# A change to a kernel

A Trainium2 kernel in raw Bass for eight cores. Each change is traced through the code before it is run; then its result is given, and at the end why.

## The inputs

From the reference program:

~~~python
D_MODEL = 2048
BATCH = 1
SEQ = 256
DEPTH = 1
D_MIX = D_MODEL
D_CONV = D_MIX // 2
CONV_GROUPS = 16
CONV_WIDTH = 3
D_MLSTM = D_MIX - D_CONV
MLSTM_HEADS = 4
MLSTM_HEAD_DIM = D_MLSTM // MLSTM_HEADS
MLSTM_CHUNK = 64
N_KEYS = 128
N_EXPERTS = N_KEYS * N_KEYS
PEER_HEADS = 8
PEER_TOPK = 16
D_KEY = 256
PEER_BLOCK = 128
EPS = 1e-6
D_IN_PROJ = 3 * D_CONV + 4 * D_MLSTM + 2 * MLSTM_HEADS
kernel_name = "hymba_conv_mlstm_peer_layer"
_drawn_inputs = setup_inputs
def setup_inputs(seed: int = 0) -> dict:
    key = jax.random.key(seed)
    ks = jax.random.split(key, 16)
    f32 = jnp.float32
    nrm = lambda k, shape, s: jax.random.normal(k, shape, f32) * s
    x = jax.random.normal(ks[0], (BATCH, SEQ, D_MODEL), f32)
    norm_mix_g = 1.0 + nrm(ks[1], (DEPTH, D_MODEL), 0.02)
    w_in = nrm(ks[2], (DEPTH, D_MODEL, D_IN_PROJ), D_MODEL ** -0.5)
    b_igate = nrm(ks[3], (DEPTH, MLSTM_HEADS), 0.1)
    b_fgate = jnp.linspace(3.0, 6.0, MLSTM_HEADS, dtype=f32)[None, :] + nrm(ks[4], (DEPTH, MLSTM_HEADS), 0.1)
    conv_w = nrm(ks[5], (DEPTH, CONV_WIDTH, D_CONV), CONV_WIDTH ** -0.5)
    mlstm_norm_g = 1.0 + nrm(ks[6], (DEPTH, D_MLSTM), 0.02)
    w_out = nrm(ks[7], (DEPTH, D_MIX, D_MODEL), D_MIX ** -0.5)
    norm_ffn_g = 1.0 + nrm(ks[8], (DEPTH, D_MODEL), 0.02)
    w_query = nrm(ks[9], (DEPTH, D_MODEL, PEER_HEADS * D_KEY), D_MODEL ** -0.5)
    sub_keys_1 = nrm(ks[10], (DEPTH, N_KEYS, D_KEY // 2), (D_KEY // 2) ** -0.5)
    sub_keys_2 = nrm(ks[11], (DEPTH, N_KEYS, D_KEY // 2), (D_KEY // 2) ** -0.5)
    expert_u = nrm(ks[12], (DEPTH, N_EXPERTS, D_MODEL), D_MODEL ** -0.5)
    expert_v = nrm(ks[13], (DEPTH, N_EXPERTS, D_MODEL), PEER_HEADS ** -0.5)
    norm_final_g = 1.0 + nrm(ks[14], (D_MODEL,), 0.02)
    return {"x": x, "norm_mix_g": norm_mix_g, "w_in": w_in, "b_igate": b_igate,
            "b_fgate": b_fgate, "conv_w": conv_w, "mlstm_norm_g": mlstm_norm_g,
            "w_out": w_out, "norm_ffn_g": norm_ffn_g, "w_query": w_query,
            "sub_keys_1": sub_keys_1, "sub_keys_2": sub_keys_2, "expert_u": expert_u,
            "expert_v": expert_v, "norm_final_g": norm_final_g}
def setup_inputs(seed=0):
    import zlib
    import numpy as np
    out = dict(_drawn_inputs(seed))
    spreads = {}
    factors = {'b_igate': 200.0, 'mlstm_norm_g': 11.384, 'norm_final_g': 21.516, 'norm_ffn_g': 11.915}
    for name, (base, spread) in spreads.items():
        noise = np.random.default_rng([zlib.crc32(name.encode()), seed]).standard_normal(out[name].shape)
        drawn = base * np.exp(spread * noise) if base else spread * noise
        out[name] = __import__('jax').numpy.asarray(drawn.astype(out[name].dtype))
    for name, factor in factors.items():
        out[name] = (out[name] * factor).astype(out[name].dtype)
    return out
~~~

## The kernel

This version passes the check below. Parts that the changes do not touch are left out, as marked.

~~~python
from contextlib import ExitStack
import concourse.bass as bass
from concourse import mybir
ALU = mybir.AluOpType
ACT = mybir.ActivationFunctionType
AX_X = mybir.AxisListType.X
F32 = mybir.dt.float32
U32 = mybir.dt.uint32
P = 128
CORES = 8
EPS = 1e-6
LOWEST = -3.4028234663852886e38
FAR = 1e30
EXP_FLOOR = -200.0
T, D = 256, 2048
OWN = T // CORES
C = D // P
UC = C // 2
NH, DH = 4, 256
DC, DM = 1024, 1024
NK, DK = 128, 128
PH, TOPK = 8, 16
HALF = TOPK // 2
BLOCK = D // 4
UW = 2048
MATRICES = (("q", 8), ("k", 8), ("cx", 8), ("cc", 8), ("v", 8), ("cb", 8), ("o", 8), ("out", 16),
            ("query0", 8), ("query1", 8))
FIRST = {}
WEIGHT_TILES = 0
for _name, _n in MATRICES:
    FIRST[_name] = WEIGHT_TILES
    WEIGHT_TILES += _n
SLOTS = 16
IN_FLIGHT = 5
SHARES = 4
NAMED_BANKS = (4, 7, 5, 6)
COUNT_BANK = 6
SPREAD_BANKS = (5, 7)
SMALL = {}
SMALL_W = 0
for _name, _n in (("g_mix", C), ("gate_w", C * 2 * NH), ("b_i", 1), ("b_f", 1), ("start", 1), ("causal", OWN),
                  ("same_token", P), ("taps", 3 * DC // P), ("g_ml", DM // P), ("keys", 2 * NK)):
    SMALL[_name] = slice(SMALL_W, SMALL_W + _n)
    SMALL_W += _n
def hybrid_layer(nc, x, small, gains, weights, expert_u, expert_v, out):
    with ExitStack() as ctx:
        def sb(name, shape, dt=F32):
            return ctx.enter_context(nc.sbuf_tensor(name, shape, dt))
        def sem(name):
            return ctx.enter_context(nc.semaphore(name))
        ring = sb("ring", [P, SLOTS, UW])
        x_nat = sb("x_nat", [P, 2, D])
        xnT = sb("xnT", [P, C, T])
        work = sb("work", [P, 2 * D])
        gate_w = work[:, :].rearrange("p (g k m) -> p g k m", g=2, m=P)
        G = work[:, 0:D]
        GT = work[:, D:2 * D].rearrange("p (k m) -> p k m", m=P)
        sxT = sb("sxT", [P, C, P])
        smalls = sb("smalls", [P, SMALL_W])
# ... lines 60 to 71 left out
        Z, E, LF, F_SUM, A, ONES, VALID = (rows[:, i, :] for i in range(7))
        SEEN_BIAS = rows[:, 3, :]
# ... lines 74 to 87 left out
        X_SQ, X_MS, X_ROOT, X_INV, X_TMP = (col(2 * i, 2) for i in range(5))
        M_MAX, F_OWN, M_T, LIMIT, NQ, DEN = (col(10 + i) for i in range(6))
        SQ, MS, ROOT, INV, TMP, WARM, EPS_COL, TOKEN_AHEAD = (col(16 + i) for i in range(8))
        area = x_nat[:, :, :].rearrange("p a d -> p (a d)")
        taken = [0]
        def after_window(words):
            taken[0] += words
            assert taken[0] <= 2 * D
            return area[:, taken[0] - words:taken[0]]
        pairs = lambda n: after_window(2 * n).rearrange("p (s n) -> p s n", s=2)
        scores, left = pairs(NK), pairs(T)
        cand = after_window(T)
        top_v, top_i, top_f = pairs(TOPK), pairs(TOPK).bitcast(U32), pairs(TOPK)
        best_v, best_i = after_window(TOPK), after_window(TOPK).bitcast(U32)
        half_i, half_f, found = pairs(TOPK).bitcast(U32), pairs(TOPK), pairs(TOPK)
        match = after_window(2 * TOPK * TOPK).rearrange("p (s k a) -> p s k a", s=2, a=TOPK)
        idx_f = pairs(TOPK)
        gate, dots, acts = pairs(TOPK), pairs(TOPK), pairs(TOPK)
        total = after_window(2)
        spread = after_window(2 * TOPK * OWN).rearrange("p (g k t) -> p g k t", g=2, t=OWN)
        idx, v_idx = sb("idx", [P, 2, TOPK], U32), sb("v_idx", [P, 2, TOPK], U32)
        unused, sharers, kept = after_window(TOPK), after_window(TOPK), after_window(TOPK)
        own_spot, count = after_window(TOPK), after_window(TOPK * OWN)
        beyond = pairs(TOPK)
        per_share = lambda: after_window(SHARES * TOPK).rearrange("p (r k) -> p r k", k=TOPK)
        four = lambda n: after_window(n * SHARES).rearrange("p (i r) -> p i r", r=SHARES)
        spot_i, spot_f, key, top_key = after_window(TOPK).bitcast(U32), after_window(TOPK), after_window(TOPK), after_window(HALF)
        share_key, share_i, share_acts, share = four(1), four(3).bitcast(U32), per_share(), four(1)
        alone, share_f, same_key = ([after_window(TOPK) for _ in range(3)], [four(3) for _ in range(3)],
                                    [per_share() for _ in range(3)])
        turned = sxT[:, :, :].rearrange("p k m -> p (k m)")
        named = (turned, work[:, D - TOPK:2 * D - TOPK])
        own_names, named_or_own = work[:, 2 * D - TOPK:2 * D], work[:, D - TOPK:2 * D]
        to_column = [t.rearrange("p (r n) -> p r n", r=SHARES) for t in (turned, work[:, D:2 * D], turned)]
        to_row = [rows[:, 2 * i:2 * i + 2, :].rearrange("p a t -> p (a t)").rearrange("p (r m) -> p r m", m=P)
                  for i in range(2)] + [mixT[:, :, :].rearrange("p c t -> p (c t)").rearrange("p (r m) -> p r m", m=P)]
        products = [xnT[:, i * UC:(i + 1) * UC, :].rearrange("p k t -> p (k t)") for i in range(2)]
        ps = ctx.enter_context(nc.psum_tensor("ps", [P, 8, 512], F32))
        flat = ps[:, :, :].rearrange("p b n -> p (b n)")
        chunks = flat.rearrange("p (k t) -> p k t", t=T)
        x_rep = flat[:, 0:D]
        gathered = [sem(f"gathered{s}") for s in range(SLOTS)]
        landed = [sem(f"landed{s}") for s in range(SLOTS)]
        x_landed = [sem(f"x_landed{a}") for a in range(2)]
        small_landed, gains_landed, out_stored = sem("small_landed"), sem("gains_landed"), sem("out_stored")
        rest_stored = sem("rest_stored")
        constants, own_taken, own_copied = sem("constants"), sem("own_taken"), sem("own_copied")
        gains_spread, gains_copied = sem("gains_spread"), sem("gains_copied")
        tile_used, dotted, summed = sem("tile_used"), sem("dotted"), sem("summed")
        dve_step, warm = sem("dve_step"), sem("warm")
        x_squared, x_mean, x_root, x_inv, xs_dve, xs_act = (
            sem("x_squared"), sem("x_mean"), sem("x_root"), sem("x_inv"), sem("xs_dve"), sem("xs_act"))
        x_turned, xnT_dve, xnT_act = sem("x_turned"), sem("xnT_dve"), sem("xnT_act")
        gate_w_ready, gates_done, gate_act, gate_dve = (
            sem("gate_w_ready"), sem("gates_done"), sem("gate_act"), sem("gate_dve"))
        q_copied, q_turned, qT_ready = sem("q_copied"), sem("q_turned"), sem("qT_ready")
        G_copied, G_turned, GT_ready, S_done, sw_ready, sw_turned, swT_ready = (
            sem("G_copied"), sem("G_turned"), sem("GT_ready"), sem("S_done"), sem("sw_ready"),
            sem("sw_turned"), sem("swT_ready"))
        sx_done, sxT_ready, h_ready, h_squared, h_mean, h_root = (
            sem("sx_done"), sem("sxT_ready"), sem("h_ready"), sem("h_squared"), sem("h_mean"),
            sem("h_root"))
        cx_copied, u_ready, u_turned, uT_ready = (
            sem("cx_copied"), sem("u_ready"), sem("u_turned"), sem("uT_ready"))
        cb_copied, cb_turned, conv_ready = (
            sem("cb_copied"), sem("cb_turned"), sem("conv_ready"))
        o_ready, ml_ready, ml_turned, mix_ready = (
            sem("o_ready"), sem("ml_ready"), sem("ml_turned"), sem("mix_ready"))
        x1_ready, squared, sum_done, root_done, xn2_ready, xn2_turned, xn2T_ready, rep_done = (
            sem("x1_ready"), sem("squared"), sem("sum_done"), sem("root_done"),
            sem("xn2_ready"), sem("xn2_turned"), sem("xn2T_ready"), sem("rep_done"))
        s_done, s_copied, soft_in, soft_out, idx_ready, acts_ready, v_idx_ready, spread_ready = (
            sem("s_done"), sem("s_copied"), sem("soft_in"), sem("soft_out"), sem("idx_ready"), sem("acts_ready"),
            sem("v_idx_ready"), sem("spread_ready"))
        idx_named, names_copied, shares_found, routes_ready, shares_ready, main_ready, mixed = (
            sem("idx_named"), sem("names_copied"), sem("shares_found"), sem("routes_ready"), sem("shares_ready"),
            sem("main_ready"), sem("mixed"))
        spots_known, counted, beyond_ready, apart_ready = (
            sem("spots_known"), sem("counted"), sem("beyond_ready"), sem("apart_ready"))
        y_sum_done, y_root_done, out_ready = (
            sem("y_sum_done"), sem("y_root_done"), sem("out_ready"))
        def slot(n):
            return n % SLOTS
        def wait_landed(eng, n):
            if n < WEIGHT_TILES:
                eng.wait_ge(landed[slot(n)], 16 * (n // SLOTS + 1))
            else:
                eng.wait_ge(gathered[slot(n)], 16 * ((n - WEIGHT_TILES) // SLOTS + 1))
        def u_tile(g, k):
            return WEIGHT_TILES + TOPK * g + k
        def v_tile(g, k):
            return u_tile(g, k) + 2 * TOPK
        def last_of(name):
            return FIRST[name] + dict(MATRICES)[name]
        def free_slot(eng, n):
            before = n - SLOTS
            if before < 0:
                return
            if before < WEIGHT_TILES:
                eng.wait_ge(tile_used, before + 1)
                return
            m = before - WEIGHT_TILES
            if m < 2 * TOPK:
                eng.wait_ge(dotted, m + 1)
            else:
                eng.wait_ge(summed, m - 2 * TOPK + 1)
        with nc.Block() as block:
            @block.sync
            def _(sp):
                for a in range(2):
                    sp.dma_start(x_nat[:, a, :], x[a * P:(a + 1) * P, :]).then_inc(x_landed[a], 16)
                for n in range(WEIGHT_TILES):
                    free_slot(sp, n)
                    sp.dma_start(ring[:, slot(n), :], weights[n]).then_inc(landed[slot(n)], 16)
                sp.wait_ge(out_ready, 1)
                sp.dma_start(out[:, 0:T], x1[:, 0:T]).then_inc(out_stored, 16)
                sp.wait_ge(out_stored, 16)
                sp.wait_ge(rest_stored, 16)
            @block.gpsimd
            def _(pool):
                pool.memset(ident, 0.0).then_inc(constants, 1)
                pool.iota(place[:, :], [[1, T]], base=0, channel_multiplier=0,
                          allow_small_or_imprecise_dtypes=True).then_inc(constants, 1)
                pool.wait_ge(constants, 2)
                pool.affine_select(out=ident, in_=ident, compare_op=ALU.not_equal, fill=1.0, base=0,
                                   pattern=[[-1, P]], channel_multiplier=1).then_inc(constants, 1)
                pool.wait_ge(small_landed, 16)
                for g in range(2):
                    src = part("gate_w").rearrange("p (k n) -> p k n", k=C)[:, :, g * NH:(g + 1) * NH]
                    nc.gpsimd.tensor_copy(gate_w[:, g, :, :].rearrange("p k (h t) -> p k h t", h=NH),
                                          src.unsqueeze(3).broadcast_to([P, C, NH, OWN])).then_inc(gate_w_ready, 1)
                pool.wait_ge(sx_done, 4)
                pool.iota(own_spot, [[P, TOPK]], base=P, channel_multiplier=1,
                          allow_small_or_imprecise_dtypes=True).then_inc(spots_known, 1)
                pool.iota(count, [[1, TOPK * OWN]], base=0, channel_multiplier=0,
                          allow_small_or_imprecise_dtypes=True).then_inc(spots_known, 1)
                for g in range(2):
                    for k in range(TOPK):
                        if k % HALF == 0:
                            pool.wait_ge(idx_ready, 2 * g + k // HALF + 1)
                        n = u_tile(g, k)
                        free_slot(pool, n)
                        if g == 0 and k >= IN_FLIGHT:
                            wait_landed(pool, u_tile(0, k - IN_FLIGHT))
                        pool.indirect_dma_start(
                            ring[:, slot(n), :], None, expert_u,
                            bass.IndirectOffsetOnAxis(ap=idx[:, g, k:k + 1], axis=0))\
                            .then_inc(gathered[slot(n)], 16)
                for g in range(2):
                    pool.wait_ge(v_idx_ready, g + 1)
                    for k in range(TOPK):
                        n = v_tile(g, k)
                        free_slot(pool, n)
                        pool.indirect_dma_start(
                            ring[:, slot(n), :], None, expert_v,
                            bass.IndirectOffsetOnAxis(ap=v_idx[:, g, k:k + 1], axis=0),
                            bounds_check=NK * NK - 1, oob_is_err=False).then_inc(gathered[slot(n)], 16)
            @block.tensor
            def _(pe):
                def weight_tile(n):
                    wait_landed(pe, n)
                    return ring[:, slot(n), :]
                def project(name, lhs, groups, bank):
                    rows_of, width = P // groups, 1024 // groups
                    for i in range(8):
                        w = weight_tile(FIRST[name] + i)
                        for kk in range(2):
                            k = 2 * i + kk
                            for g in range(groups):
                                last = nc.tensor.matmul(
                                    ps[g * rows_of:(g + 1) * rows_of, bank, 0:width], lhs(k, g),
                                    w[:, kk * 1024 + g * width:kk * 1024 + (g + 1) * width],
                                    start=k == 0, stop=k == C - 1)
                        last.then_inc(tile_used, 1)
                own = lambda k, g: xnT[:, k, T - OWN:T]
                own_and_before = lambda k, g: xnT[:, k, T - 64:T]
                pe.wait_ge(constants, 3)
                pe.wait_ge(x_landed[1], 16)
# ... lines 266 to 278 left out
                for g in range(2):
                    for k in range(C):
                        if g == 0 and k % 2 == 0:
                            pe.wait_ge((xnT_dve, xnT_act)[k // 2 % 2], k // 4 * 2 + 2)
                        last = nc.tensor.matmul(ps[:, 0, g * T:(g + 1) * T], gate_w[:, g, k, :], xnT[:, k, :],
                                                start=k == 0, stop=k == C - 1)
                    last.then_inc(gates_done, 1)
# ... lines 286 to 295 left out
                def turn_G(j):
                    pe.wait_ge(G_copied, j + 1)
                    if j >= 2:
                        pe.wait_ge(GT_ready, j - 1)
                    for c in range(4):
                        last = nc.tensor.transpose(ps[:, 2 + j % 2, c * P:(c + 1) * P],
                                                   G[:, j * BLOCK + c * P:j * BLOCK + (c + 1) * P], ident)
                    last.then_inc(G_turned, 1)
# ... lines 304 to 316 left out
                for k in range(C):
                    if k % 4 == 0:
                        pe.wait_ge(GT_ready, k // 4 + 1)
                    last = nc.tensor.matmul(ps[:, 1, 0:T], GT[:, k, :], xnT[:, k, :], start=k == 0, stop=k == C - 1)
                last.then_inc(S_done, 1)
                project("cx", own_and_before, 2, 2)
# ... lines 323 to 368 left out
                for b in range(4):
                    last = nc.tensor.matmul(ps[:, b, :], same_token[b * OWN:(b + 1) * OWN, :],
                                            xn2[b * OWN:(b + 1) * OWN, :], start=True, stop=True)
                last.then_inc(rep_done, 1)
                def name_quarter(g, i):
                    pe.wait_ge(idx_ready, 2 * g + i // 2 + 1)
                    if g == 1:
                        pe.wait_ge(names_copied, i + 1)
                    for k in range(4):
                        last = nc.tensor.matmul(ps[:, NAMED_BANKS[i], k * P:(k + 1) * P],
                                                idx_f[:, g, 4 * i + k:4 * i + k + 1].broadcast_to([P, P]), ident,
                                                start=True, stop=True)
                    last.then_inc(idx_named, 1)
# ... lines 382 to 400 left out
                def main_part(g, start, stop):
                    pe.wait_ge(main_ready, g + 1)
                    return nc.tensor.matmul(ps[:, SPREAD_BANKS[g], :], ident,
                                            spread[:, g, :, :].rearrange("p k t -> p (k t)"), start=start, stop=stop,
                                            skip_group_check=True)
                def shared_part(i, start, stop):
                    pe.wait_ge(shares_ready, i + 1)
                    for r in range(SHARES):
                        last = nc.tensor.matmul(ps[:, SPREAD_BANKS[(i + 1) // 2], :], to_row[i][:, r, :], to_column[i][:, r, :],
                                                start=start and r == 0, stop=stop and r == SHARES - 1,
                                                skip_group_check=True)
                    return last
                def count_sharers(i, start, stop):
                    pe.wait_ge(routes_ready, i + 1)
                    for r in range(SHARES):
                        last = nc.tensor.matmul(ps[:, COUNT_BANK, :], to_row[i][:, r, :], to_column[i][:, r, :],
                                                start=start and r == 0, stop=stop and r == SHARES - 1,
                                                skip_group_check=True)
                    last.then_inc(counted, 1)
# ... lines 420 to 427 left out
                for g in range(2):
                    pe.wait_ge(spread_ready, g + 1)
                    for k in range(TOPK):
                        if g == 0 and k == HALF:
                            shared_part(2, False, False)
                            main_part(1, False, True).then_inc(mixed, 1)
                        v = weight_tile(v_tile(g, k))
                        for b in range(4):
                            last = nc.tensor.matmul(ps[b * OWN:(b + 1) * OWN, 4, :], spread[:, g, k, :],
                                                    v[:, b * BLOCK:(b + 1) * BLOCK], start=False,
                                                    stop=g == 1 and k == TOPK - 1, skip_group_check=True)
                        last.then_inc(summed, 1)
                pe.wait_ge(squared, 2)
# ... lines 441 to 443 left out
            def _(act):
# ... lines 445 to 448 left out
                for a in range(2):
                    act.wait_ge(x_landed[a], 16)
                    nc.scalar.activation(xnT[:, a * UC:(a + 1) * UC, :].rearrange("p k t -> p (k t)"), x_nat[:, a, :], ACT.Square,
                                         accum_out=X_SQ[:, a:a + 1]).then_inc(x_squared, 1)
                act.wait_ge(x_mean, 1)
                nc.scalar.activation(X_ROOT, X_MS, ACT.Sqrt).then_inc(x_root, 1)
                act.wait_ge(x_inv, 1)
                act.wait_ge(own_taken, 1)
                nc.scalar.activation(x_nat[:, 1, :], x_nat[:, 1, :], ACT.Copy, scale=X_INV[:, 1:2]).then_inc(xs_act, 1)
                act.wait_ge(small_landed, 16)
                for k in range(C):
                    if k // 2 % 2 == 1:
                        act.wait_ge(x_turned, k // 2 + 1)
                        nc.scalar.activation(xnT[:, k, :], chunks[:, k, :], ACT.Copy, scale=g_mix[:, k:k + 1])\
                            .then_inc(xnT_act, 1)
                act.wait_ge(gate_dve, 1)
# ... lines 465 to 471 left out
                for i, g in enumerate((g_ffn, g_final)):
                    nc.scalar.activation(g[:, :], ps[:, 2 + i, :], ACT.Copy).then_inc(gains_copied, 1)
                act.wait_ge(tile_used, last_of("q"))
                nc.scalar.activation(q_sb[:, :], ps[:, 1, 0:T], ACT.Copy).then_inc(q_copied, 1)
                for j in range(4):
                    act.wait_ge(tile_used, FIRST["k"] + 2 * (j + 1))
                    nc.scalar.activation(G[:, j * BLOCK:(j + 1) * BLOCK], ps[:, 4 + j, :], ACT.Copy, scale=DH ** -0.5)\
                        .then_inc(G_copied, 1)
                act.wait_ge(sw_turned, 1)
                nc.scalar.activation(swT[:, :, :].rearrange("p a m -> p (a m)"), ps[:, 1, T:2 * T], ACT.Copy)\
                    .then_inc(swT_ready, 1)
                act.wait_ge(tile_used, last_of("cx"))
                nc.scalar.activation(u_nat, ps[:, 2, :], ACT.Copy).then_inc(cx_copied, 1)
                act.wait_ge(u_turned, 1)
                nc.scalar.activation(uT[:, :, :].rearrange("p (b c) t -> p c b t", b=2),
                                     ps[:, 2, :].rearrange("p (c b t) -> p c b t", c=4, b=2), ACT.Copy)\
                    .then_inc(uT_ready, 1)
                act.wait_ge(h_ready, 1)
                nc.scalar.activation(q_sb[:, :], h_sb, ACT.Square, accum_out=SQ).then_inc(h_squared, 1)
                act.wait_ge(h_mean, 1)
                nc.scalar.activation(ROOT, MS, ACT.Sqrt).then_inc(h_root, 1)
                act.wait_ge(tile_used, last_of("cb"))
                nc.scalar.activation(cb_sb, ps[:, 1, 0:T], ACT.Copy).then_inc(cb_copied, 1)
                act.wait_ge(tile_used, last_of("o"))
                nc.scalar.activation(sig_o, ps[:, 3, 0:DH], ACT.Sigmoid).then_inc(o_ready, 1)
                act.wait_ge(o_ready, 1)
                nc.scalar.activation(WARM, WARM, ACT.Sqrt)
                act.wait_ge(x1_ready, 1)
                nc.scalar.activation(xn2, x1, ACT.Square, accum_out=SQ).then_inc(squared, 1)
                act.wait_ge(sum_done, 1)
                nc.scalar.activation(ROOT, ps[:, 5, 0:1], ACT.Sqrt, scale=1.0 / D, bias=EPS_COL).then_inc(root_done, 1)
                def copy_names(g):
                    for i in range(4):
                        act.wait_ge(idx_named, 4 * g + i + 1)
                        nc.scalar.activation(named[g][:, i * BLOCK:(i + 1) * BLOCK], ps[:, NAMED_BANKS[i], :], ACT.Copy)\
                            .then_inc(names_copied, 1)
                def routes(i):
                    act.wait_ge(shares_found, (1, 3, 3)[i])
                    act.wait_ge(spots_known, 2)
                    for r in range(SHARES):
                        nc.scalar.activation(to_row[i][:, r, :], place[:, 0:P], ACT.Abs,
                                             bias=share_f[i][:, 1, r:r + 1]).then_inc(apart_ready, 1)
                        nc.scalar.activation(to_column[i][:, r, :], count, ACT.Abs,
                                             bias=share_f[i][:, 2, r:r + 1]).then_inc(apart_ready, 1)
                    act.wait_ge(apart_ready, 2 * SHARES * (i + 1))
                    nc.scalar.activation(to_row[i], to_row[i], ACT.Relu, scale=-1.0, bias=ONES[:, 0:1])
                    nc.scalar.activation(to_column[i], to_column[i], ACT.Relu, scale=-1.0, bias=ONES[:, 0:1])\
                        .then_inc(routes_ready, 1)
                for g in range(2):
                    act.wait_ge(tile_used, last_of(f"query{g}"))
                    nc.scalar.activation(q_sb[:, :], ps[:, 4 + g, 0:T], ACT.Copy).then_inc(q_copied, 1)
                    act.wait_ge(s_done, g + 1)
                    nc.scalar.activation(scores[:, :, :].rearrange("p s n -> p (s n)"), ps[:, 7 - g, 0:2 * NK], ACT.Copy)\
                        .then_inc(s_copied, 1)
                    if g == 1:
                        copy_names(0)
                    act.wait_ge(soft_in, g + 1)
                    nc.scalar.activation(gate[:, g, :], gate[:, g, :], ACT.Exp).then_inc(soft_out, 1)
                copy_names(1)
                routes(0)
                routes(1)
                for g in range(2):
                    act.wait_ge(dotted, TOPK * (g + 1))
                    nc.scalar.activation(acts[:, g, :], dots[:, g, :], ACT.Gelu).then_inc(acts_ready, 1)
                    act.wait_ge(mixed, g + 1)
                    nc.scalar.activation(spread[:, g, :, :].rearrange("p k t -> p (k t)"), ps[:, SPREAD_BANKS[g], :], ACT.Copy)\
                        .then_inc(spread_ready, 1)
                    if g == 0:
                        routes(2)
                nc.scalar.activation(WARM, WARM, ACT.Sqrt)
                act.wait_ge(summed, 2 * TOPK)
                nc.scalar.activation(xn2, ps[:, 4, :], ACT.Square, accum_out=SQ).then_inc(squared, 1)
                act.wait_ge(y_sum_done, 1)
                nc.scalar.activation(ROOT, ps[:, 5, 0:1], ACT.Sqrt, scale=1.0 / D, bias=EPS_COL).then_inc(y_root_done, 1)
                act.wait_ge(out_ready, 2)
                act.dma_start(out[:, T:], x1[:, T:]).then_inc(rest_stored, 16)
            @block.vector
            def _(dve):
                steps = [0]
                def chain(ins):
                    steps[0] += 1
                    ins.then_inc(dve_step, 1)
                    dve.wait_ge(dve_step, steps[0])
                def inverse_root(ms, root, inv, tmp):
                    chain(nc.vector.reciprocal(inv, root))
                    chain(nc.vector.scalar_tensor_tensor(out=tmp, in0=inv, scalar=-0.5, in1=inv, op0=ALU.mult, op1=ALU.mult))
                    chain(nc.vector.tensor_tensor(tmp, tmp, ms, ALU.mult))
                    chain(nc.vector.scalar_tensor_tensor(out=inv, in0=tmp, scalar=1.5, in1=inv, op0=ALU.add, op1=ALU.mult))
# ... lines 560 to 572 left out
                for k in range(C):
                    if k // 2 % 2 == 0:
                        dve.wait_ge(x_turned, k // 2 + 1)
                        nc.vector.tensor_scalar(xnT[:, k, :], chunks[:, k, :], g_mix[:, k:k + 1], None, ALU.mult)\
                            .then_inc(xnT_dve, 1)
                dve.wait_ge(constants, 2)
# ... lines 579 to 623 left out
                def tap(w, dst):
                    return nc.vector.tensor_tensor(dst, uT[:, :, 30 + w:30 + w + OWN],
                                                   taps[:, w, :].unsqueeze(2).broadcast_to([P, 8, OWN]), ALU.mult)
                dve.wait_ge(uT_ready, 1)
# ... lines 628 to 650 left out
                def inverse_root_of_mean(summed_up, rooted):
                    dve.wait_ge(summed_up, 2)
                    chain(nc.vector.tensor_scalar(MS, ps[:, 7, 0:1], 1.0 / D, EPS, ALU.mult, ALU.add))
                    dve.wait_ge(rooted, 1)
                    chain(nc.vector.reciprocal(INV, ROOT))
                    chain(nc.vector.scalar_tensor_tensor(out=TMP, in0=INV, scalar=MS, in1=INV, op0=ALU.mult, op1=ALU.mult))
                    chain(nc.vector.tensor_scalar(TMP, TMP, -0.5, 1.5, ALU.mult, ALU.add))
# ... lines 658 to 666 left out
                def top8(groups):
                    for src, values, places, _ in groups:
                        last = nc.vector.max(values[:, 0:HALF], src)
                    chain(last)
                    for src, values, places, _ in groups:
                        last = nc.vector.max_index(places[:, 0:HALF], values[:, 0:HALF], src)
                    return last
                def next8(groups):
                    for src, values, _, spare in groups:
                        last = nc.vector.match_replace(spare, values[:, 0:HALF], src, LOWEST)
                    chain(last)
                    for _, values, _, spare in groups:
                        last = nc.vector.max(values[:, HALF:], spare)
                    chain(last)
                    for _, values, places, spare in groups:
                        last = nc.vector.max_index(places[:, HALF:], values[:, HALF:], spare)
                    return last
                def experts_of(g, i):
                    ks = slice(i * HALF, (i + 1) * HALF)
# ... lines 686 to 697 left out
                def query_turned(g):
                    dve.wait_ge(q_turned, g + 2)
                    nc.vector.tensor_copy(qT[:, :, :].rearrange("p c m -> p (c m)"), ps[:, 4 + g, T:2 * T])\
                        .then_inc(qT_ready, 1)
                def choose(g):
                    dve.wait_ge(s_copied, g + 1)
                    by_key = [(scores[:, s, :], top_v[:, s, :], top_i[:, s, :], left[:, s, 0:NK]) for s in range(2)]
                    chain(top8(by_key))
                    chain(next8(by_key))
                    chain(nc.vector.tensor_tensor(cand.rearrange("p (a b) -> p a b", b=TOPK),
                                                  top_v[:, 0, :].unsqueeze(2).broadcast_to([P, TOPK, TOPK]),
                                                  top_v[:, 1, :].unsqueeze(1).broadcast_to([P, TOPK, TOPK]), ALU.add))
                    nc.vector.tensor_copy(top_f, top_i)
                    by_pair = [(cand, best_v, best_i, left[:, 0, :])]
                    chain(top8(by_pair))
                    experts_of(g, 0)
                    chain(next8(by_pair))
                    experts_of(g, 1)
                    nc.vector.tensor_scalar(gate[:, g, :], best_v[:, :], best_v[:, 0:1], None, ALU.subtract)\
                        .then_inc(soft_in, 1)
                    dve.wait_ge(soft_out, g + 1)
                    chain(nc.vector.tensor_reduce(total[:, g:g + 1], gate[:, g, :], AX_X, ALU.add))
                    chain(nc.vector.reciprocal(total[:, g:g + 1], total[:, g:g + 1]))
                    chain(nc.vector.tensor_scalar(gate[:, g, :], gate[:, g, :], total[:, g:g + 1], None, ALU.mult))
                def dot(g, k):
                    n = u_tile(g, k)
                    done = TOPK * g + k
                    if done >= 2:
                        dve.wait_ge(dotted, done - 1)
                    wait_landed(dve, n)
                    u = ring[:, slot(n), :]
                    nc.vector.scalar_tensor_tensor(out=products[k % 2], in0=u, scalar=1.0, in1=x_rep, op0=ALU.mult, op1=ALU.mult,
                                                   accum_out=dots[:, g, k:k + 1]).then_inc(dotted, 1)
                def find_shares(i):
                    dve.wait_ge(names_copied, (4, 8, 8)[i])
                    table = (named[0], named_or_own, named[1])[i]
                    for half in (slice(0, HALF), slice(HALF, TOPK)):
                        last = nc.vector.max_index(spot_i[:, half], idx_f[:, i // 2, half], table)
                    chain(last)
                    chain(nc.vector.tensor_scalar(spot_f, spot_i, float(P), None, ALU.add))
                    if i != 1:
                        dve.wait_ge(spots_known, 1)
                        chain(nc.vector.tensor_tensor(key, spot_f, own_spot, ALU.not_equal))
                        chain(nc.vector.tensor_tensor(key, key, spot_f, ALU.mult))
                    else:
                        chain(nc.vector.scalar_tensor_tensor(out=key, in0=spot_f, scalar=float(P + TOPK * P),
                                                             in1=spot_f, op0=ALU.is_lt, op1=ALU.mult))
                        chain(nc.vector.tensor_tensor(key, key, alone[0], ALU.mult))
                    chain(nc.vector.max(top_key, key))
                    chain(nc.vector.tensor_scalar(share_key[:, 0, :], top_key[:, 0:SHARES], 0.5, None, ALU.max))
                    nc.vector.tensor_scalar(alone[i], key, share_key[:, 0, SHARES - 1:SHARES], None, ALU.is_lt)
                    nc.vector.tensor_tensor(same_key[i], key.unsqueeze(1).broadcast_to([P, SHARES, TOPK]),
                                            share_key[:, 0, :].unsqueeze(2).broadcast_to([P, SHARES, TOPK]), ALU.is_equal)
                    chain(nc.vector.tensor_copy(share_i[:, 2, :], share_key[:, 0, :]))
                    nc.vector.tensor_scalar(share_i[:, 0, :], share_i[:, 2, :], 7, None, ALU.logical_shift_right)
                    chain(nc.vector.tensor_scalar(share_i[:, 1, :], share_i[:, 2, :], P - 1, None, ALU.bitwise_and))
                    chain(nc.vector.tensor_scalar(share_f[i][:, 0:2, :], share_i[:, 0:2, :], -1.0, None, ALU.mult))
                    nc.vector.tensor_scalar(share_f[i][:, 2, :], share_f[i][:, 0, :], float(OWN), TOKEN_AHEAD, ALU.mult, ALU.subtract)\
                        .then_inc(shares_found, 1)
                def give_shares(i):
                    chain(nc.vector.tensor_tensor(share_acts, same_key[i],
                                                  acts[:, i // 2, :].unsqueeze(1).broadcast_to([P, SHARES, TOPK]), ALU.mult))
                    chain(nc.vector.tensor_reduce(share[:, 0, :], share_acts, AX_X, ALU.add))
                    dve.wait_ge(counted, i + 1)
                    nc.vector.tensor_tensor(to_row[i], to_row[i], share[:, 0, :].unsqueeze(2).broadcast_to([P, SHARES, P]),
                                            ALU.mult).then_inc(shares_ready, 1)
                def look_beyond(g):
                    dve.wait_ge(counted, (1, 3)[g])
                    chain(nc.vector.tensor_reduce(sharers, ps[:, COUNT_BANK, :].rearrange("p (k t) -> p k t", t=OWN), AX_X, ALU.max))
                    nc.vector.tensor_scalar(beyond[:, g, :], sharers, 0.0, float(NK * NK), ALU.is_equal, ALU.mult)\
                        .then_inc(beyond_ready, 1)
                def weigh(g):
                    lists = ((0, 1), (2,))[g]
                    dve.wait_ge(acts_ready, g + 1)
                    chain(nc.vector.tensor_tensor(acts[:, g, :], acts[:, g, :], gate[:, g, :], ALU.mult))
                    of = acts[:, g, :]
                    for i in lists:
                        chain(nc.vector.tensor_tensor(kept, of, alone[i], ALU.mult))
                        of = kept
                    chain(nc.vector.scalar_tensor_tensor(out=unused, in0=kept, scalar=0.0, in1=beyond[:, g, :],
                                                         op0=ALU.is_equal, op1=ALU.mult))
                    nc.vector.tensor_tensor(v_idx[:, g, :], unused, idx[:, g, :], ALU.add).then_inc(v_idx_ready, 1)
                    nc.vector.tensor_tensor(spread[:, g, :, :], kept.unsqueeze(2).broadcast_to([P, TOPK, OWN]),
                                            same_token[:, 0:OWN].unsqueeze(1).broadcast_to([P, TOPK, OWN]), ALU.mult)\
                        .then_inc(main_ready, 1)
                    for i in lists:
                        give_shares(i)
                query_turned(0)
                choose(0)
                nc.vector.tensor_copy(own_names, idx_f[:, 0, :])
                chain(nc.vector.scalar_tensor_tensor(out=cand[:, 0:OWN], in0=place[:, 0:OWN], scalar=-float(OWN),
                                                     in1=same_token[:, 0:OWN], op0=ALU.add, op1=ALU.mult))
                chain(nc.vector.tensor_reduce(TOKEN_AHEAD, cand[:, 0:OWN], AX_X, ALU.add))
                dve.wait_ge(rep_done, 1)
                for k in range(3):
                    dot(0, k)
                query_turned(1)
                choose(1)
                find_shares(0)
                for k in range(3, 6):
                    dot(0, k)
                find_shares(1)
                for k in range(6, 9):
                    dot(0, k)
                find_shares(2)
                for k in range(9, 12):
                    dot(0, k)
                look_beyond(0)
                for k in range(12, TOPK):
                    dot(0, k)
                dot(1, 0)
                weigh(0)
                for k in range(1, 12):
                    dot(1, k)
                look_beyond(1)
                for k in range(12, TOPK):
                    dot(1, k)
# ... lines 815 to 820 left out
def build_program():
    nc = bass.Bass("TRN2", target_bir_lowering=False)
    dram = lambda name, shape, kind="ExternalInput": nc.dram_tensor(name, shape, F32, kind=kind).ap()
    hybrid_layer(nc, dram("x_window", (T, D)), dram("small", (P, SMALL_W)), dram("gains", (4, 2 * BLOCK + P)),
                 dram("weights", (WEIGHT_TILES, P, UW)), dram("expert_u", (NK * NK, D)), dram("expert_v", (NK * NK, D)),
                 dram("out", (P, BLOCK), "ExternalOutput"))
    return nc
def kernel(x, norm_mix_g, w_in, b_igate, b_fgate, conv_w, mlstm_norm_g, w_out, norm_ffn_g, w_query, sub_keys_1,
           sub_keys_2, expert_u, expert_v, norm_final_g):
# ... lines 830 to 833 left out
    def two_chunks(w):
        return w.reshape(8, 2, P, 1024).transpose(0, 2, 1, 3).reshape(8, P, UW)
    cols = lambda c0: w_in[:, c0:c0 + 1024]
    k_T = cols(3 * DC + DM).T.reshape(NH, 2, P, 4, BLOCK).transpose(3, 1, 2, 0, 4).reshape(8, P, UW)
# ... lines 838 to 865 left out
    r = run_bass_kernel_spmd(build_program(), in_maps, core_ids=list(range(CORES)))
    return np.concatenate([r.results[c]["out"].reshape(4, OWN, BLOCK).transpose(1, 0, 2).reshape(OWN, D)
                           for c in range(CORES)])[None]
~~~

## The check

Each version is built for the chip and then run in the instruction-level simulator with its race detector on. The run must end, and the outputs must be finite and agree with the reference within bounds. A version can fail by a data race, a semaphore race, a deadlock, NaN or inf, wrong values, a read of memory that it has not written, or a refusal by the build. The simulator fills memory that was never written with NaN and refuses most reads of bytes that still belong to an earlier tile. The race detector takes semaphore waits and drains, with what follows from them, as order. Queue order serves between TensorE's matmuls and transposes, except in the row-tile case below; on another engine it does not order a compute instruction's write after an earlier compute instruction's read, whatever the distance. It also counts as data races, when nothing orders them, two engines on one PSUM bank and 32-partition quadrant, reads included; two matmuls from different row tiles of one tiling mode into one bank and quadrant; and two Pool instructions in which different Q7 cores both read or both write the same 16 partitions, the cores being counted from each operand's start partition. A wait on an engine's compute instruction covers its earlier compute instructions. Most reads of SBUF or PSUM bytes last written under another tensor's name are refused, padding included.

## Change 1, to the kernel above

~~~diff
--- before.py
+++ after.py
@@ -33,6 +33,7 @@
 SLOTS = 16
 IN_FLIGHT = 5
 SHARES = 4
+BY_POOL = (5, 8, 11, 14)
 NAMED_BANKS = (4, 7, 5, 6)
 COUNT_BANK = 6
 SPREAD_BANKS = (5, 7)
@@ -121,7 +122,7 @@
         to_column = [t.rearrange("p (r n) -> p r n", r=SHARES) for t in (turned, work[:, D:2 * D], turned)]
         to_row = [rows[:, 2 * i:2 * i + 2, :].rearrange("p a t -> p (a t)").rearrange("p (r m) -> p r m", m=P)
                   for i in range(2)] + [mixT[:, :, :].rearrange("p c t -> p (c t)").rearrange("p (r m) -> p r m", m=P)]
-        products = [xnT[:, i * UC:(i + 1) * UC, :].rearrange("p k t -> p (k t)") for i in range(2)]
+        x_spread_sb = xnT[:, 0:UC, :].rearrange("p k t -> p (k t)")
         ps = ctx.enter_context(nc.psum_tensor("ps", [P, 8, 512], F32))
         flat = ps[:, :, :].rearrange("p b n -> p (b n)")
         chunks = flat.rearrange("p (k t) -> p k t", t=T)
@@ -132,6 +133,7 @@
         small_landed, gains_landed, out_stored = sem("small_landed"), sem("gains_landed"), sem("out_stored")
         rest_stored = sem("rest_stored")
         constants, own_taken, own_copied = sem("constants"), sem("own_taken"), sem("own_copied")
+        x_spread, multiplied, summed_by_act = sem("x_spread"), sem("multiplied"), sem("summed_by_act")
         gains_spread, gains_copied = sem("gains_spread"), sem("gains_copied")
         tile_used, dotted, summed = sem("tile_used"), sem("dotted"), sem("summed")
         dve_step, warm = sem("dve_step"), sem("warm")
@@ -179,6 +181,8 @@
             return u_tile(g, k) + 2 * TOPK
         def last_of(name):
             return FIRST[name] + dict(MATRICES)[name]
+        def dve_dots(m):
+            return m - sum(1 for k in BY_POOL if k < m)
         def free_slot(eng, n):
             before = n - SLOTS
             if before < 0:
@@ -187,8 +191,10 @@
                 eng.wait_ge(tile_used, before + 1)
                 return
             m = before - WEIGHT_TILES
-            if m < 2 * TOPK:
-                eng.wait_ge(dotted, m + 1)
+            if m in BY_POOL:
+                eng.wait_ge(summed_by_act, BY_POOL.index(m) + 1)
+            elif m < 2 * TOPK:
+                eng.wait_ge(dotted, dve_dots(m + 1))
             else:
                 eng.wait_ge(summed, m - 2 * TOPK + 1)
         with nc.Block() as block:
@@ -221,11 +227,18 @@
                           allow_small_or_imprecise_dtypes=True).then_inc(spots_known, 1)
                 pool.iota(count, [[1, TOPK * OWN]], base=0, channel_multiplier=0,
                           allow_small_or_imprecise_dtypes=True).then_inc(spots_known, 1)
+                def multiply(k):
+                    pool.wait_ge(x_spread, 1)
+                    wait_landed(pool, u_tile(0, k))
+                    u = ring[:, slot(u_tile(0, k)), :]
+                    nc.gpsimd.tensor_tensor(u, u, x_spread_sb, ALU.mult).then_inc(multiplied, 1)
                 for g in range(2):
                     for k in range(TOPK):
                         if k % HALF == 0:
                             pool.wait_ge(idx_ready, 2 * g + k // HALF + 1)
                         n = u_tile(g, k)
+                        if g == 1 and k in BY_POOL:
+                            multiply(k)
                         free_slot(pool, n)
                         if g == 0 and k >= IN_FLIGHT:
                             wait_landed(pool, u_tile(0, k - IN_FLIGHT))
@@ -517,6 +530,11 @@
                     nc.scalar.activation(to_row[i], to_row[i], ACT.Relu, scale=-1.0, bias=ONES[:, 0:1])
                     nc.scalar.activation(to_column[i], to_column[i], ACT.Relu, scale=-1.0, bias=ONES[:, 0:1])\
                         .then_inc(routes_ready, 1)
+                def sum_product(i):
+                    act.wait_ge(multiplied, i + 1)
+                    u = ring[:, slot(u_tile(0, BY_POOL[i])), :]
+                    nc.scalar.activation(u, u, ACT.Copy, accum_out=dots[:, 0, BY_POOL[i]:BY_POOL[i] + 1])\
+                        .then_inc(summed_by_act, 1)
                 for g in range(2):
                     act.wait_ge(tile_used, last_of(f"query{g}"))
                     nc.scalar.activation(q_sb[:, :], ps[:, 4 + g, 0:T], ACT.Copy).then_inc(q_copied, 1)
@@ -527,11 +545,19 @@
                         copy_names(0)
                     act.wait_ge(soft_in, g + 1)
                     nc.scalar.activation(gate[:, g, :], gate[:, g, :], ACT.Exp).then_inc(soft_out, 1)
+                    if g == 0:
+                        act.wait_ge(rep_done, 1)
+                        nc.scalar.activation(x_spread_sb, x_rep, ACT.Copy).then_inc(x_spread, 1)
                 copy_names(1)
                 routes(0)
+                sum_product(0)
+                sum_product(1)
                 routes(1)
+                sum_product(2)
+                sum_product(3)
+                act.wait_ge(summed_by_act, len(BY_POOL))
                 for g in range(2):
-                    act.wait_ge(dotted, TOPK * (g + 1))
+                    act.wait_ge(dotted, dve_dots(TOPK * (g + 1)))
                     nc.scalar.activation(acts[:, g, :], dots[:, g, :], ACT.Gelu).then_inc(acts_ready, 1)
                     act.wait_ge(mixed, g + 1)
                     nc.scalar.activation(spread[:, g, :, :].rearrange("p k t -> p (k t)"), ps[:, SPREAD_BANKS[g], :], ACT.Copy)\
@@ -720,13 +746,12 @@
                     chain(nc.vector.reciprocal(total[:, g:g + 1], total[:, g:g + 1]))
                     chain(nc.vector.tensor_scalar(gate[:, g, :], gate[:, g, :], total[:, g:g + 1], None, ALU.mult))
                 def dot(g, k):
+                    if g == 0 and k in BY_POOL:
+                        return
                     n = u_tile(g, k)
-                    done = TOPK * g + k
-                    if done >= 2:
-                        dve.wait_ge(dotted, done - 1)
                     wait_landed(dve, n)
                     u = ring[:, slot(n), :]
-                    nc.vector.scalar_tensor_tensor(out=products[k % 2], in0=u, scalar=1.0, in1=x_rep, op0=ALU.mult, op1=ALU.mult,
+                    nc.vector.scalar_tensor_tensor(out=u, in0=u, scalar=1.0, in1=x_rep, op0=ALU.mult, op1=ALU.mult,
                                                    accum_out=dots[:, g, k:k + 1]).then_inc(dotted, 1)
                 def find_shares(i):
                     dve.wait_ge(names_copied, (4, 8, 8)[i])
@@ -788,7 +813,7 @@
                 chain(nc.vector.scalar_tensor_tensor(out=cand[:, 0:OWN], in0=place[:, 0:OWN], scalar=-float(OWN),
                                                      in1=same_token[:, 0:OWN], op0=ALU.add, op1=ALU.mult))
                 chain(nc.vector.tensor_reduce(TOKEN_AHEAD, cand[:, 0:OWN], AX_X, ALU.add))
-                dve.wait_ge(rep_done, 1)
+                dve.wait_ge(x_spread, 1)
                 for k in range(3):
                     dot(0, k)
                 query_turned(1)
~~~

### Trace

1. The hunks in order.
 - `BY_POOL = (5, 8, 11, 14)`: four dots of group 0 leave the Vector engine.
 - `products` goes; `x_spread_sb` names xnT chunks 0–7 ([128, 2048] fp32).
 - New semaphores: `x_spread`, `multiplied`, `summed_by_act`.
 - `dve_dots(m)` and `free_slot` recount `dotted`.
 - Pool: `multiply(k)` works in place on a ring slot, before the group 1 gather into it.
 - ScalarE: `sum_product(i)` works on the same slot and writes a `dots` column; a copy of `x_rep` (banks 0–3) fills `x_spread_sb`; the Gelu waits are recounted.
 - VectorE: `dot` skips BY_POOL, drops its `dotted` wait and writes in place. The wait before the first dot becomes `x_spread`.

2. Slots and counts. WEIGHT_TILES is 7·8+16+16 = 88, so `u_tile(0,k)` = 88+k in slot (8+k)%16, and `u_tile(1,k)` = 104+k and `v_tile(0,k)` = 120+k share that slot. For `u_tile(1,0)`, m=0: `dotted >= dve_dots(1)` = 1. For k=4: 5. For k=5: `summed_by_act >= 1`. For k=6: dve_dots(7) = 6, and the sixth VectorE dot is indeed k=6 (0,1,2,3,4,6). For k=15: 12, the twelfth. `v_tile(0,k)` has m=16+k and waits 13+k, which is dot(1,k). v_tile(0,15) waits 28, the total. Gelu waits 12 and 28. `v_tile(1,k)` has m=32+k and still takes `summed`. The arithmetic agrees.

3. Who writes `x_spread_sb`, and what still needs those bytes? ScalarE waits `rep_done`, then copies `x_rep`. PE's printed reads of xnT are the gates, S and projections, all issued before the rep matmuls; a wait on an engine's compute instruction covers its earlier compute instructions. VectorE's earlier accesses lie behind `soft_in` 1. ScalarE's own earlier writes to xnT all come no later than the `xnT_act` increments that PE waited for, so `rep_done` comes after them too. Previously VectorE overwrote the same bytes after `rep_done` and `soft_out` 1, an almost identical point. The lines allocating some aliases (74–87) are left out, but the old write constrained them equally.

4. Can the ScalarE read of banks 0–3 meet another engine there? PE's printed later matmuls use banks 4–7. VectorE's dots read 0–3, and `dve.wait_ge(x_spread, 1)` precedes the first of them. While the copy runs, VectorE finishes `choose(0)`, whose operands are SBUF. The PSUM page states that two readers of one bank collide as well; the replaced wait is exactly what keeps these two apart. ScalarE's later PSUM reads touch 4–7.

5. In-place VectorE dots. `out=u, in0=u`, with `x_rep` in PSUM: one PSUM tensor input, equal starts. Before, `products[k % 2]` was reused, hence the `dotted` wait. Each dot now writes its own slot and column. Slot 8 is written by dot(0,0), then by the gather behind `dotted >= 1`, then by dot(1,0) behind `gathered[8] >= 32`. No write overtakes an earlier read.

6. Does the removed wait leave another VectorE hazard uncovered? Scratch between dots (`spot_i`, `key`, `share_i`, `cand`, `left`) is reused with `chain` between: in `find_shares`, the unchained `alone[i]` and `same_key[i]` are followed by chained steps before `key` is rewritten. `sharers`, read unchained in `look_beyond(0)`, is rewritten only after `weigh(0)` has chained several times. `kept`, read unchained for `main_ready`, is rewritten after the chains of `give_shares`. `experts_of` is partly left out, but its neighbours did not change.

7. Pool multiply. `multiply(5)` waits `x_spread` and `gathered[13] >= 16`, so the row is in. Operands are SBUF, fp32, partitions 0–127; each Q7 core touches its own 16 partitions. `multiplied` 1 lets ScalarE read; ScalarE rewrites `u` and increments `summed_by_act`; the gather into slot 13 waits for it. Slots 13, 0, 3 and 6 are alike, and no VectorE dot of group 0 touches them.

8. Semaphore sharing: can group 1's increment of `gathered[3]` satisfy the group 0 wait? The group 1 gather of k=11 is issued after `multiply(11)` passed `>= 16`. For VectorE slots, `dotted` implies that the wait has passed. `dotted`, `multiplied` and `summed_by_act` each have one incrementing engine, completing in order.

9. Is there a cycle among Pool, ScalarE and VectorE?
 - `multiply(5)` comes after gathers 0–4, needing dots 0–4. Dots 3 and 4 follow `find_shares(0)`, which needs `names_copied` 4, from `copy_names(0)`. No product is needed.
 - ScalarE does `copy_names(1)` and `routes(0)` (`shares_found` 1), then `sum_product(0)`.
 - `multiply(8)` needs dots 6 and 7, after `find_shares(1)`; that needs `names_copied` 8, given before `routes(0)`.
 - `routes(1)` needs `shares_found` 3, after dots 6 and 7 only.
 - `multiply(11)` needs dots 9 and 10, which follow `find_shares(2)`.
 - `multiply(14)` needs dots 12 and 13, after `look_beyond(0)`, which waits `counted` 1.

10. That last wait deserves care. `count_sharers(0)` needs `routes_ready` 1, already given. PE lines 420–427 are left out; even if PE wanted `routes_ready` 2 first, `routes(1)` precedes `sum_product(2)`. PE cannot have wanted `main_ready` 1 before `count_sharers(0)`, since `weigh(0)` follows `look_beyond(0)`. So dots 12 and 13 proceed, `multiply(14)` runs, `summed_by_act` reaches 4, Gelu gives `acts_ready` 1, and `weigh(0)` continues. dot(1,0) before it needs only gather 0 of group 1.

11. Values. The ACTIVATE accumulator adds its fp32 results along the free dimension, as the Trainium skill's page "ScalarE activation tables" says, so Copy with `accum_out` gives the dot. `act.wait_ge(summed_by_act, len(BY_POOL))` precedes Gelu's read of those four columns, closing the same-engine read after write. Both groups then have 16 columns.

12. Skipped v rows: an index pushed past the bound leaves the slot's old bytes. For `v_tile(0,k)` these used to be raw group 1 u rows; now they are u·x products. They are written and finite, and are multiplied by `spread`, the same weight as before, so the stale factor drops out where that weight is 0. Order into PE is carried by `dotted`, then Pool's gather, then `gathered`.

13. Weighing: the riskiest new access is the four-bank ScalarE read beside the dots, closed by `dve.wait_ge(x_spread, 1)`; next is slot reuse after the Pool product, closed by `summed_by_act`. No cycle or miscount was found. Unseen lines leave small doubt. The forecast is a pass.

Verdict before the run: it passes the check (chance of passing: 87 in 100).

### Result

The version passed the check.

## Why change 1 passed

A near version failed with a data race:

~~~text
PsumBankConflict: PSUM bank conflict (core 0): DVE READ(ps) and the earlier Activation READ(ps) both use PSUM bank 0, partitions 0-31, and nothing orders them: the earlier instruction is Activation instruction #40 and engine DVE is only synchronized with Activation instructions through #39.
Prior Instruction I-1647 : ACT Activation out=[dt.float32@xnT_set:[[4096, 128], [1, 2048]]] in=[dt.float32@ps_set:[[4096, 128], [1, 2048]], 0, 1, 0] func=ActivationFunctionType.Copy  update:S[x_spread]++1
[cut]
~~~

From that version to this one:

~~~diff
--- before.py
+++ after.py
@@ -814,5 +814,5 @@
                                                      in1=same_token[:, 0:OWN], op0=ALU.add, op1=ALU.mult))
                 chain(nc.vector.tensor_reduce(TOKEN_AHEAD, cand[:, 0:OWN], AX_X, ALU.add))
-                dve.wait_ge(rep_done, 1)
+                dve.wait_ge(x_spread, 1)
                 for k in range(3):
                     dot(0, k)
~~~

The change makes ScalarE read `x_rep`, banks 0 to 3 on all partitions, in `nc.scalar.activation(x_spread_sb, x_rep, ACT.Copy).then_inc(x_spread, 1)`. Every VectorE dot reads the same four banks as `in1=x_rep`. The Trainium skill's PSUM page says that two engines on one bank and 32-partition quadrant at once raise `PSUM_COLLISION`, reads against reads included, so the two streams must be ordered although neither writes PSUM.

`dve.wait_ge(x_spread, 1)` before the first dot does this. The copy itself follows `act.wait_ge(rep_done, 1)`, so one wait covers both the PE result and the copy.

The near version kept `dve.wait_ge(rep_done, 1)`. That orders VectorE after PE only. Its message names a DVE READ of `ps` against the Activation copy I-1647, instruction #40, on bank 0, partitions 0-31, with DVE synchronized only through #39. The DVE instruction is cut; it is likely the first dot, and #39 is likely the Exp behind `soft_out`. The only printed difference is the wait, so it is what removes the conflict. Before the change no ScalarE read of `x_rep` is printed, and `rep_done` was enough there. The bank rule is a chip rule by the skill page; no chip run is shown.

The trace in hindsight. The forecast was right. Step 4 decided it: it named the two readers of banks 0 to 3, cited the read-against-read collision and closed it with the `x_spread` wait. Recounted: 88 weight tiles, `dve_dots` of 7 is 6 and of 16 is 12, 28 VectorE dots in all, and slots 13, 0, 3 and 6 for the Pool products.

Steps 3, 6 and 10 touched left-out lines (74 to 87, `experts_of`, and PE lines 420 to 427) and said so. The pass settles those doubts for the checker: no deadlock, no race on the reused xnT bytes, and no harm from the `dotted` wait taken out of `dot`.

To carry over. When a change gives a second engine a read of a PSUM tensor that another engine already reads, check that a wait orders the two readers by bank and quadrant; a wait on the tensor's producer does not.
